# A change to a kernel

A Trainium2 kernel in raw Bass. Each change is traced through the code before it is run; then its result is given, and at the end why.

## The inputs

From the reference program:

~~~python
D_MODEL = 1024
BATCH = 1
SEQ = 1024
DEPTH = 2
GRID_W = 64
CTX_LEN = 256
HEAD_DIM = 64
RET_HEADS = D_MODEL // (2 * HEAD_DIM)
NA_HEADS = D_MODEL // (2 * HEAD_DIM)
RET_W = RET_HEADS * HEAD_DIM
NA_W = NA_HEADS * HEAD_DIM
MIX_W = RET_W + NA_W
AB_IN = 4 * RET_W + 3 * NA_W
RET_CHUNK = 128
RET_DECAY_BASE = 5.0
GN_EPS = 1e-5
NA_KH = 8
NA_KW = 16
SWA_HEADS = D_MODEL // HEAD_DIM
SWA_KV_HEADS = SWA_HEADS // 4
SWA_WINDOW = 128
SWA_BLOCK = 128
SWA_IN = (SWA_HEADS + 2 * SWA_KV_HEADS) * HEAD_DIM
ROPE_BASE = 10000.0
MOE_GROUPS = 4
MOE_EPG = 8
MOE_EXPERTS = MOE_GROUPS * MOE_EPG
MOE_TOPK = 2
MOE_FF = D_MODEL // 2
MOE_BLOCK = 128
NORM_EPS = 1e-6
NEG_INF = -1e30
kernel_name = 'hybrid_retention_natten_swa_hmoe_dit'
_drawn_inputs = setup_inputs
def setup_inputs(seed: int = 0) -> dict:
    key = jax.random.key(seed)
    ks = jax.random.split(key, 22)
    d = D_MODEL
    n_even, n_odd = (DEPTH + 1) // 2, DEPTH // 2
    nrm = lambda k, shape, s: jax.random.normal(k, shape, jnp.float32) * s
    decay = RET_DECAY_BASE + jnp.arange(RET_HEADS, dtype=jnp.float32)
    return {
        'x': nrm(ks[0], (BATCH, SEQ, d), 1.0),
        'c': nrm(ks[1], (BATCH, d), 1.0),
        'ctx': nrm(ks[2], (BATCH, CTX_LEN, d), 1.0),
        'c_ctx': nrm(ks[3], (d,), 1.0),
        'ada_w': nrm(ks[4], (DEPTH, d, 6 * d), 0.5 * d ** -0.5),
        'ada_b': nrm(ks[5], (DEPTH, 6 * d), 0.02),
        'norm_g': 1.0 + nrm(ks[6], (DEPTH, 2, d), 0.02),
        'final_g': 1.0 + nrm(ks[7], (d,), 0.02),
        'ab_w_in': nrm(ks[8], (n_even, d, AB_IN), d ** -0.5),
        'ab_w_out': nrm(ks[9], (n_even, MIX_W, d), MIX_W ** -0.5),
        'ret_decay': decay + nrm(ks[10], (n_even, 2, RET_HEADS), 0.1),
        'ret_gn': 1.0 + nrm(ks[11], (n_even, RET_W), 0.02),
        'na_rpb': nrm(ks[12], (n_even, NA_HEADS, 2 * NA_KH - 1, 2 * NA_KW - 1), 0.1),
        'swa_w_in': nrm(ks[13], (n_odd, d, SWA_IN), d ** -0.5),
        'swa_w_out': nrm(ks[14], (n_odd, SWA_HEADS * HEAD_DIM, d), (SWA_HEADS * HEAD_DIM) ** -0.5),
        'swa_sink': nrm(ks[15], (n_odd, SWA_HEADS), 0.5),
        'router_g_w': nrm(ks[16], (DEPTH, d, MOE_GROUPS), d ** -0.5),
        'router_g_b': nrm(ks[17], (DEPTH, MOE_GROUPS), 0.01),
        'router_e_w': nrm(ks[18], (DEPTH, d, MOE_EXPERTS), d ** -0.5),
        'router_e_b': nrm(ks[19], (DEPTH, MOE_EXPERTS), 0.01),
        'expert_w_gu': nrm(ks[20], (DEPTH, MOE_EXPERTS, d, 2 * MOE_FF), d ** -0.5),
        'expert_w_down': nrm(ks[21], (DEPTH, MOE_EXPERTS, MOE_FF, d), MOE_FF ** -0.5),
    }
def setup_inputs(seed=0):
    import zlib
    import numpy as np
    out = dict(_drawn_inputs(seed))
    spreads = {}
    factors = {'norm_g': 3.157,
     'final_g': 8.203,
     'ret_gn': 8.0,
     'na_rpb': 8.0,
     'swa_sink': 64.0,
     'router_g_b': 8.0,
     'router_e_b': 6.137}
    for name, (base, spread) in spreads.items():
        noise = np.random.default_rng([zlib.crc32(name.encode()), seed]).standard_normal(out[name].shape)
        drawn = base * np.exp(spread * noise) if base else spread * noise
        out[name] = __import__('jax').numpy.asarray(drawn.astype(out[name].dtype))
    for name, factor in factors.items():
        out[name] = (out[name] * factor).astype(out[name].dtype)
    return out
~~~

## The kernel

This version passes the check below. Parts that the changes do not touch are left out, as marked.

~~~python
import itertools
from contextlib import ExitStack
import numpy as np
import concourse.bass as bass
from concourse import mybir
ALU = mybir.AluOpType
ACT = mybir.ActivationFunctionType
AXX = mybir.AxisListType.X
F32 = mybir.dt.float32
I32 = mybir.dt.int32
P = 128
D = 1024
# ... lines 13 to 35 left out
C_ID, C_RF, C_RB, C_DI, C_TRI, C_ONE = 0, 128, 256, 384, 512, 640
# ... lines 37 to 44 left out
C_N = C_KEY + 32
# ... lines 46 to 106 left out
def program(nc, A, out):
    with ExitStack() as ctx:
# ... lines 109 to 116 left out
        cst = sb("cst", [P, C_N])
# ... lines 118 to 120 left out
        PS = ctx.enter_context(nc.psum_tensor("PS", [P, 8, 512], F32))
        def R(a, n):
            return ar[:, a:a + n]
        ident = cst[:, C_ID:C_ID + P]
# ... lines 125 to 253 left out
        class Moe:
# ... lines 255 to 283 left out
            def load(self, sp, i):
                x = self.pieces[i]
                if x["freed"] is not None:
                    f = self.pieces[x["freed"]]
                    sp.wait_ge(*done(f"{self.n}_" + dict(g="ga", u="gu", d="dn")[f["part"]], f["last"] + 1))
# ... lines 289 to 309 left out
        for before, after in (("ss1", "fin_ss"), ("n1_ms1", "fin_ms"), ("n1_rt1", "fin_rt"), ("xn1", "c1_xs")):
            share(("{}",), before, after, NT)
        for before, after in (("masks_in", "band_in1"), ("gain_in", "sink_in"), ("cos_in0", "cos_in1"), ("cos_in1", "fg_in")):
            share(("{}",), before, after, 16)
        for before, after in (("dec_ln", "dec_pos"), ("dec_pos", "dec_exp"), ("silu_c", "rpb_scaled")):
# ... lines 315 to 392 left out
        def ada_sp(sp):
# ... lines 394 to 396 left out
            sp.dma_start(cst[:, :], A["cst"]).then_inc(S("consts"), 16)
# ... lines 398 to 472 left out
        def ada_turn(pe, s):
# ... lines 474 to 478 left out
            for c in range(4):
                at = slice(32 * c, 32 * c + 2)
                for k in range(KC):
                    tr = nc.tensor.matmul(PS[32 * c:32 * c + 32, 4 + s, 2 * k:2 * k + 2],
                                          modrow[s][at].rearrange("s (p k) -> s k p", k=KC)[:, k, :], cst[at, C_ID + 32 * c:C_ID + 32 * c + 2],
# ... lines 484 to 509 left out
        def ada_dve(dve):
# ... lines 511 to 522 left out
            nc.vector.tensor_tensor(dec[:, 6], LGM, cst[:, C_PQ:C_PQ + 16], ALU.mult)
            nc.vector.tensor_tensor(dec[:, 7], LGM, cst[:, C_PK:C_PK + 16], ALU.mult)
            nc.vector.tensor_scalar(dec[:, 8], LGM, float(P), None, ALU.mult)
            for h in range(8):
                last = nc.vector.tensor_scalar(DM[:, h * P:h * P + P], cst[:, C_RF:C_RF + P], LGM[:, 2 * h:2 * h + 1], None, ALU.mult)
            ch(last)
            for h in range(8):
                d = DM[:, h * P:h * P + P]
                last = nc.vector.scalar_tensor_tensor(out=d, in0=cst[:, C_RB:C_RB + P], scalar=LGM[:, 2 * h + 1:2 * h + 2],
# ... lines 532 to 535 left out
            ch(nc.vector.tensor_tensor(DV, DV, bcast_mid(cst[:, C_DI:C_DI + P], 8), ALU.mult))
# ... lines 537 to 560 left out
                nc.scalar.activation(ssq[:, t:t + 1], ssq[:, t:t + 1], ACT.Sqrt).then_inc(S(f"n1_rt{l}"), 1)
            def evict(t):
                act.wait_ge(*done(f"n1_tr{l}", t + 1))
                s = 0 if t < XT else 1
                for k in range(KC // 2):
                    last = nc.scalar.activation(hT[l][:, k, t * P:t * P + P], PS[:, 2 * (t % 2) + k // 4, (k % 4) * P:(k % 4 + 1) * P],
                                                ACT.Identity, bias=colab[:, l, s, 0, k:k + 1], scale=colab[:, l, s, 1, k:k + 1])
                last.then_inc(S(f"n1_ea{l}"), 1)
            def ahead(t):
                if t < NT:
                    if l == 1:
                        act.wait_ge(*done("c0_x", t + 1))
                    squares(t)
                    root(t)
            ahead(0)
            ahead(1)
            if l == 0:
                act.wait_ge(*done("rpb_out", 16))
                act.wait_ge(*done("cols0", 2))
            else:
                act.wait_ge(*done("cols_in", 32))
            evict(0)
            def before(i):
                ahead(i + 2)
                if i + 1 < NT:
                    evict(i + 1)
                if l == 0 and i == 2 * NT:
                    for q in range(2):
                        act.wait_ge(*done(f"mod_out{q}", 16 * (ADA - 2)))
            proj_act(act, (pa, pc)[l], before=before)
        def n1_dve(dve, l):
            ch = chain(dve)
            def norm(t):
                r = ssq[:, t:t + 1]
                dve.wait_ge(*done(f"ss{l}", t + 1))
                nc.vector.tensor_scalar(r, r, 1.0 / D, EPS, ALU.mult, ALU.add).then_inc(S(f"n1_ms{l}"), 1)
                dve.wait_ge(*done(f"n1_rt{l}", t + 1))
                ch(nc.vector.reciprocal(r, r))
                if t >= 2:
                    dve.wait_ge(*done(f"n1_tr{l}", t - 1))
                nc.vector.tensor_scalar(xn[l][t % 2], n1_src(l, t), r, None, ALU.mult).then_inc(S(f"xn{l}"), 1)
            def evict(t):
                dve.wait_ge(*done(f"n1_tr{l}", t + 1))
                s = 0 if t < XT else 1
                for k in range(KC // 2, KC):
                    last = nc.vector.tensor_scalar(hT[l][:, k, t * P:t * P + P], PS[:, 2 * (t % 2) + k // 4, (k % 4) * P:(k % 4 + 1) * P],
                                                   colab[:, l, s, 1, k:k + 1], colab[:, l, s, 0, k:k + 1], ALU.mult, ALU.add)
                last.then_inc(S(f"n1_ed{l}"), 1)
            combine = cmb_tile(dve, 0)
            def ahead(t):
                if t < NT:
                    if l == 1:
                        combine(t)
                    norm(t)
            ahead(0)
            ahead(1)
            if l == 0:
                ada_evict(dve, 1)
                ada_columns(dve, 0)
                ada_columns(dve, 1)
                dve.wait_ge(*done("cols0", 2))
            else:
                dve.wait_ge(*done("cols_in", 32))
            evict(0)
            def before(i):
                ahead(i + 2)
                if i + 1 < NT:
                    evict(i + 1)
                if l == 0 and i % 2 and i < 2 * NT:
                    ada_evict(dve, 2 + i // 2)
                if i == (NT, 0)[l]:
                    dve.wait_ge(*done(f"cos_in{l}", 16))
            proj_dve(dve, (pa, pc)[l], before)
        def n1_pe(pe, l):
            def turn(t):
                pe.wait_ge(*done(f"xn{l}", t + 1))
                if t >= 2:
                    pe.wait_ge(*done(f"n1_ea{l}", t - 1))
                    pe.wait_ge(*done(f"n1_ed{l}", t - 1))
                xv = xn[l][t % 2].rearrange("p (m k) -> p k m", k=KC)
# ... lines 641 to 646 stand in the diff
                    turn(i + 1)
                if i < NT:
                    pe.wait_ge(*done(f"n1_ea{l}", i + 1))
                    pe.wait_ge(*done(f"n1_ed{l}", i + 1))
                if l == 0 and i % 2 and i < 2 * NT:
                    ada_product(pe, 2 + i // 2)
            proj_pe(pe, (pa, pc)[l], before)
        class Proj:
            def __init__(self, name, w, wring, kinds, l, before, stage=stages[TR + 2304], turned_banks=(6, 7)):
                self.stage, self.turned_banks = stage, turned_banks
                self.before = before
                self.name, self.w, self.ring, self.l = name, w, wring, l
                self.units, self.kinds = [], kinds
                n_act = n_dve = n_t = 0
                for c, (kind, col) in enumerate(kinds):
                    if kind in ("nk", "nq"):
                        for r, (at, n) in itertools.product(range(4), ((0, 512), (512, 512), (SEQ, CTX))):
                            n_act += 1
                            self.units.append(dict(c=c, kind=kind, t=3 * r + at // 512, r=r, at=at, n=n, rope=False, by_dve=False,
                                                   turned=False, j=n_t, ev=(f"{name}_ea", n_act)))
                        continue
                    for t in range(XT if kind in ("q0", "q1") else NT):
                        rope = kind in ("rk", "rq", "q0", "q1", "kv") and t < XT
                        by_dve = rope or kind == "kv"
                        turned = kind not in ("rv", "rg", "nv")
                        u = dict(c=c, kind=kind, t=t, rope=rope, by_dve=by_dve, turned=turned, j=n_t)
                        if by_dve:
                            n_dve += 1
                            u["ev"] = (f"{name}_ed", n_dve)
                        else:
                            n_act += 1
                            u["ev"] = (f"{name}_ea", n_act)
                        n_t += turned
                        self.units.append(u)
            def loaded(self, c):
                return 16 * (self.before[c % 2] + c // 2 + 1)
            def last_of(self, c):
                return max(i for i, u in enumerate(self.units) if u["c"] == c)
        pa = Proj("pa", A["ab_w_in"][0], Wring[0], [("rv", 1024), ("rk", 512), ("rq", 0), ("rg", 1536)], 0, (0, 0))
        pb = Proj("pb", A["ab_w_in"][0], Wring[0], [("nv", 3072), ("nk", 2560), ("nq", 2048)], 0, (2, 2))
        pc = Proj("pc", A["swa_w_in"][0], Wring[1], [("kv", 1024), ("q0", 0), ("q1", 512)], 1, (4, 3))
        for before, after in ((pa, pb), (pb, pc)):
            a, b = before.name, after.name
            share(("{}_mm",), a, b, len(before.units))
            share(("{}_tr", "{}_te"), a, b, sum(u["turned"] for u in before.units))
            share(("{}_ed",), a, b, sum(u["by_dve"] for u in before.units))
            share(("{}_ea",), a, b, sum(not u["by_dve"] for u in before.units))
        def proj_sp(sp, pr, chunks=None, after=None):
            for c, (kind, col) in enumerate(pr.kinds):
                if chunks is not None and c not in chunks:
                    continue
                if c >= 2:
                    sp.wait_ge(*done(f"{pr.name}_mm", pr.last_of(c - 2) + 1))
                elif after is not None:
                    sp.wait_ge(*done(f"{after.name}_mm", after.last_of(len(after.kinds) - 2 + c) + 1))
                sp.dma_start(pr.ring[c % 2], pr.w.rearrange("(p k) n -> p k n", k=KC)[:, :, col:col + 512])\
                    .then_inc(S(f"w_in{c % 2}"), 16)
        def proj_pe(pe, pr, before=None, after=None):
            n, stage, nb = pr.name, pr.stage, len(pr.turned_banks)
            def turn(u):
                sname, cnt = u["ev"]
                pe.wait_ge(*done(sname, cnt))
                if u["j"] >= nb:
                    pe.wait_ge(*done(f"{n}_te", u["j"] - nb + 1))
                st = stage[u["j"] % 2]
                for r in range(2 if u["kind"] == "kv" else 4):
                    tr = nc.tensor.transpose(PS[:, pr.turned_banks[u["j"] % nb], r * P:r * P + P], st[:, r * P:r * P + P], ident)
                if u["kind"] == "rk":
                    tr.then_inc(S(f"{n}_tr"), 1)
                    t = u["t"]
                    pe.wait_ge(*done("v2", t + 1))
                    if t >= 2:
                        pe.wait_ge(*done("kv_ev", t - 1))
                    for h in range(8):
                        q = 64 * (h % 2)
                        mm = nc.tensor.matmul(PS[q:q + 64, t % 2, (h // 2) * P:(h // 2 + 1) * P], st[:, h * 64:h * 64 + 64],
                                              v2[t % 2][:, 64 * 8 * (h % 2) + (h // 2) * P:][:, 0:P], start=True, stop=True)
                    mm.then_inc(S("kv_mm"), 1)
                else:
                    tr.then_inc(S(f"{n}_tr"), 1)
# ... lines 727 to 758 left out
        def proj_act(act, pr, before=None):
# ... lines 760 to 808 left out
        def proj_dve(dve, pr, before=None):
# ... lines 810 to 1037 left out
        def att_pe(pe, us, n):
# ... lines 1039 to 1049 left out
            def turn(i):
                for part, (at, w) in enumerate(turned_parts(us[i]["halves"][0]["n"])):
# ... lines 1052 to 1054 left out
                    for a, half in enumerate(us[i]["halves"]):
                        for c in range(half["n"] // P):
                            to = turned_at(a, half["n"]) + c * P
                            if at <= to < at + w:
                                tr = nc.tensor.transpose(turned_cols(to, P), xat[layer][2 * (i % 3) + a][:, c * P:c * P + P], ident)
# ... lines 1060 to 1102 left out
                b = 2 * (i % 3)
                ch(nc.vector.reciprocal(sums[:, b:b + 2], sums[:, b:b + 2]))
                for a, half in enumerate(us[i]["halves"]):
                    x = xat[layer][b + a][:, 0:half["n"]]
                    nc.vector.tensor_scalar(x, x, sums[:, b + a:b + a + 1], None, ALU.mult).then_inc(S(f"{n}_n"), 1)
            def leave(g):
                dve.wait_ge(*done(f"{n}_v", 2 * g + 2))
                src = PS[:, 7, 0:256].rearrange("p (r n) -> p r n", r=2)
                k, t = 2 * (g % (2 if layer == 0 else 4)), us[2 * g]["group"]
                if layer == 0 and t < XT:
                    dst = NO[:, k:k + 2, 0:SEQ].rearrange("p r (w c) -> p r c w", c=GRID_W)[:, :, 8 * t:8 * t + 8, :]
                    src = src.rearrange("p r (c w) -> p r c w", w=16)
                else:
                    dst = (NO if layer == 0 else AO)[:, k:k + 2, t * P:t * P + P]
                nc.vector.tensor_copy(dst, src).then_inc(S(f"{n}_o"), 1)
            if layer == 1:
                dve.wait_ge(*done("sink_in", 16))
                nc.vector.tensor_scalar(negs, negs, -1.0, None, ALU.mult).then_inc(S("negs"), 1)
                dve.wait_ge(*done("negs", 1))
            for i in range(len(us) + 4):
                if i >= 5 and i % 2:
                    leave((i - 5) // 2)
                if i < len(us):
                    soft(i)
                if 1 <= i <= len(us):
                    norm(i - 1)
        def att_act(act, us, n):
            layer = us[0]["layer"]
            def evict(i):
                for part, (at, w) in enumerate(turned_parts(us[i]["halves"][0]["n"])):
                    act.wait_ge(*done(f"{n}_t", 2 * i + part + 1))
                    if i >= 2 and part == 0:
                        act.wait_ge(*done(f"{n}_v", i - 1))
                    nc.scalar.activation(ptb[layer][i % 2][:, at:at + w], turned_cols(at, w), ACT.Copy).then_inc(S(f"{n}_pt"), 1)
            def exps(i):
                for a, half in enumerate(us[i]["halves"]):
                    b = 2 * (i % 3) + a
                    act.wait_ge(*done(f"{n}_bs", 2 * i + a + 1))
                    w = half["n"]
                    if us[i]["sink"] is not None:
                        act.wait_ge(*done(f"{n}_k", 2 * i + a + 1))
                        w += 1
                    x = xat[layer][b][:, 0:w]
                    nc.scalar.activation(x, x, ACT.Exp, bias=amx[:, b:b + 1], scale=-1.0, accum_out=sums[:, b:b + 1]).then_inc(S(f"{n}_e"), 1)
            for i in range(len(us) + 2):
                if i >= 2:
                    evict(i - 2)
                if i < len(us):
                    exps(i)
        def out_tiles(l):
            return ([8, 9] + list(range(XT))) if l == 0 else list(range(XT))
        def out_weights(sp, l):
            if l == 0:
                sp.dma_start(WO[l], A["ab_w_out"][0].rearrange("(k p) n -> p k n", p=P)).then_inc(S("o0_wo"), 16)
                return
            w = A["swa_w_out"][0].rearrange("(r j g d) n -> j d r g n", r=2, j=2, g=4)
            for j in range(2):
                for r in range(2):
                    sp.dma_start(WO[l][64 * j:64 * j + 64, 4 * r:4 * r + 4, :], w[j, :, r]).then_inc(S("o1_wo"), 16)
        def out_sp(sp, l):
            n = f"o{l}"
            with nc.allow_non_contiguous_dma("the router's weights, of few columns"):
                sp.dma_start(rw[:, :, 0:GRP], A["router_g_w"][l].rearrange("(k p) n -> p k n", p=P)).then_inc(S(f"{n}_w"), 16)
                sp.dma_start(rw[:, :, GRP:NLOG], A["router_e_w"][l].rearrange("(k p) n -> p k n", p=P)).then_inc(S(f"{n}_w"), 16)
            sp.dma_start(rb[:, 0:GRP], A["router_g_b"][l].partition_broadcast(P)).then_inc(S(f"{n}_w"), 16)
            sp.dma_start(rb[:, GRP:NLOG], A["router_e_b"][l].partition_broadcast(P)).then_inc(S(f"{n}_w"), 16)
            def load_rows(s):
                sp.dma_start(rows[:, 0:3, :], mod[l, s, 2 * D:5 * D].rearrange("(j n) -> j n", j=3).partition_broadcast(P))\
                    .then_inc(S(f"{n}_rows"), 16)
            if l == 0:
                load_rows(1)
                sp.dma_start(XR[:, XT:NT, :], A["ctx"][0].rearrange("(t p) n -> p t n", p=P)).then_inc(S("o0_ctx_in"), 16)
                sp.dma_start(XR[:, 0:XT, :], A["x"][0].rearrange("(t p) n -> p t n", p=P)).then_inc(S("o0_x_in"), 16)
            else:
                load_rows(0)
            moe = Moe(l)
            for i in range(3):
                moe.load(sp, i)
            for i, t in enumerate(out_tiles(l)):
                sp.wait_ge(*done(f"{n}_h2", 2 * i + 2))
# ... lines 1183 to 1188 stand in the diff
                if i >= 1:
                    pe.wait_ge(*done(f"{n}_me", i))
                for k in range(4):
                    tr = nc.tensor.transpose(PS[:, 0, k * P:k * P + P], RG[:, ts[i], k * P:k * P + P], ident)
                tr.then_inc(S(f"{n}_mt"), 1)
            def mixed(i, k):
                at = slice(ts[i] * P, ts[i] * P + P)
                if l == 1:
                    return AO[:, k, at]
                return mixT[i % 2][:, k, :] if k < 4 else NO[:, k - 4, at]
            def product(i, half):
                if l == 0:
                    pe.wait_ge(*done(f"{n}_me", i + 1))
                pe.wait_ge(*done(f"{n}_wo", 16 if l == 0 else 64))
                if i >= 1:
                    pe.wait_ge(*done(f"{n}_pe", 2 * (i - 1) + half + 1))
                for k in range(KC):
                    mm = nc.tensor.matmul(PS[:, 2 + half, :], mixed(i, k), WO[l][:, k, half * 512:half * 512 + 512],
                                          start=(k == 0), stop=(k == KC - 1))
                mm.then_inc(S(f"{n}_mm"), 1)
            def turn2(i):
                for half in range(2):
                    pe.wait_ge(*done(f"{n}_h2", 2 * i + half + 1))
                    if i >= 1:
                        pe.wait_ge(*done(f"{n}_he", 2 * (i - 1) + half + 1))
                    for k in range(4 * half, 4 * half + 4):
                        tr = nc.tensor.transpose(PS[:, 6 + half, (k % 4) * P:(k % 4 + 1) * P], h2[:, k * P:k * P + P], ident)
                    tr.then_inc(S(f"{n}_ht"), 1)
            def router(i):
                pe.wait_ge(*done(f"{n}_w", 64))
                pe.wait_ge(*done(f"{n}_he", 2 * i + 2))
                if i >= 1:
                    pe.wait_ge(*done(f"{n}_lg", i))
                for k in range(KC):
                    mm = nc.tensor.matmul(PS[:, 4, 0:NLOG], h2T[:, k, :], rw[:, k, :], start=(k == 0), stop=(k == KC - 1))
                mm.then_inc(S(f"{n}_r"), 1)
            def ranks(i):
                pe.wait_ge(*done(f"{n}_M", i + 1))
                if i >= 1:
                    pe.wait_ge(*done(f"{n}_rk", i))
                nc.tensor.matmul(PS[:, 5, 0:EXP], cst[:, C_TRI:C_TRI + P], MB, start=True, stop=False)
                nc.tensor.matmul(PS[:, 5, 0:EXP], cst[:, C_ONE:C_ONE + P], CC, start=False, stop=True).then_inc(S(f"{n}_rank"), 1)
            def places(i):
                pe.wait_ge(*done(f"{n}_pos", i + 1))
                for j in range(2):
                    mm = nc.tensor.matmul(PS[:, 1, 0:2 * EXP], onp[i % 2][j], rhs[i % 2][:, j, :],
                                          start=(i == 0 and j == 0), stop=(i == len(ts) - 1 and j == 1))
                mm.then_inc(S(f"{n}_acc"), 1)
            if l == 0:
                turn(0)
            for i in range(len(ts) + 2):
                if l == 0 and i + 1 < len(ts):
                    turn(i + 1)
                if i < len(ts):
# ... lines 1243 to 1254 stand in the diff
        def out_act(act, l):
            n, ts = f"o{l}", out_tiles(l)
            def evict_mix(i):
                act.wait_ge(*done(f"{n}_mt", i + 1))
                if i >= 2:
                    act.wait_ge(*done(f"{n}_mm", 2 * (i - 1)))
                nc.scalar.activation(mixT[i % 2].rearrange("p k n -> p (k n)"), PS[:, 0, :], ACT.Copy).then_inc(S(f"{n}_me"), 1)
            def square(i, half):
                act.wait_ge(*done(f"{n}_xh", 2 * i + half + 1))
                nc.scalar.activation(junk[:, half * 512:half * 512 + 512], XR[:, ts[i], half * 512:half * 512 + 512], ACT.Square,
                                     accum_out=hss[:, 2 * i + half:2 * i + half + 1]).then_inc(S(f"{n}_ss"), 1)
            def root(i):
                act.wait_ge(*done(f"{n}_ss", 2 * i + 2))
                act.wait_ge(*done(f"{n}_sb", i + 1))
                nc.scalar.activation(rstd[:, i:i + 1], hss[:, 2 * i + 1:2 * i + 2], ACT.Sqrt, bias=hbias[:, i:i + 1], scale=1.0 / D)\
                    .then_inc(S(f"{n}_rt"), 1)
            def evict_h2(i):
                if i >= 1:
                    act.wait_ge(*done(f"{n}_r", i))
                for half in range(2):
                    act.wait_ge(*done(f"{n}_ht", 2 * i + half + 1))
                    nc.scalar.activation(h2T[:, 4 * half:4 * half + 4, :].rearrange("p k n -> p (k n)"), PS[:, 6 + half, :], ACT.Copy)\
                        .then_inc(S(f"{n}_he"), 1)
            if l == 0:
                evict_mix(0)
                evict_mix(1)
            for i in range(len(ts)):
                square(i, 0)
                if i >= 1:
                    evict_h2(i - 1)
                square(i, 1)
                root(i)
                if l == 0 and i + 2 < len(ts):
                    evict_mix(i + 2)
            evict_h2(len(ts) - 1)
        def out_pool(pool, l):
            n, ts = f"o{l}", out_tiles(l)
            for i, t in enumerate(ts):
                pool.wait_ge(*done(f"{n}_rows", 32 if (l == 0 and i >= 2) else 16))
                for half in range(2):
                    c = slice(half * 512, half * 512 + 512)
                    pool.wait_ge(*done(f"{n}_xh", 2 * i + half + 1))
                    if i >= 1 and half == 0:
                        pool.wait_ge(*done(f"{n}_ht", 2 * i))
                        pool.wait_ge(*done(f"{n}_h2o", 16 * i))
                    nc.gpsimd.tensor_tensor(h2[:, c], XR[:, t, c], rows[:, 2, c], ALU.mult).then_inc(S(f"{n}_u"), 1)
        def out_dve(dve, l):
            n, ts = f"o{l}", out_tiles(l)
            ch = chain(dve)
            V = nc.vector
            iota, iom = cst[:, C_IO:C_IO + EXP], cst[:, C_IOM:C_IOM + EXP]
            def residual(i, half):
                t, c = ts[i], slice(half * 512, half * 512 + 512)
                dve.wait_ge(*done(f"{n}_mm", 2 * i + half + 1))
                V.tensor_tensor(tmpb[l][half], PS[:, 2 + half, :], rows[:, 0, c], ALU.mult).then_inc(S(f"{n}_pe"), 1)
                dve.wait_ge(*done(f"{n}_pe", 2 * i + half + 1))
                V.tensor_tensor(XR[:, t, c], XR[:, t, c], tmpb[l][half], ALU.add).then_inc(S(f"{n}_xh"), 1)
            def normed(i):
                dve.wait_ge(*done(f"{n}_rt", i + 1))
                r = rstd[:, i:i + 1]
                ch(V.reciprocal(r, r))
                for half in range(2):
                    c = slice(half * 512, half * 512 + 512)
                    dve.wait_ge(*done(f"{n}_u", 2 * i + half + 1))
                    V.scalar_tensor_tensor(out=h2[:, c], in0=h2[:, c], scalar=r, in1=rows[:, 1, c], op0=ALU.mult, op1=ALU.add)\
                        .then_inc(S(f"{n}_h2"), 1)
            def logits(i):
                dve.wait_ge(*done(f"{n}_r", i + 1))
                V.tensor_tensor(LG, PS[:, 4, 0:NLOG], rb, ALU.add).then_inc(S(f"{n}_lg"), 1)
                dve.wait_ge(*done(f"{n}_lg", i + 1))
            def first_max(x, width, m, e, q, c):
                ch(V.tensor_reduce(m, x, AXX, ALU.max))
                ch(V.tensor_scalar(q, x, m, -100.0, ALU.is_equal, ALU.mult))
                ch(V.tensor_tensor(c, q, iota[:, 0:width], ALU.add))
                ch(V.tensor_reduce(e, c, AXX, ALU.min))
            def choose(i):
                t = ts[i]
                e1, e2 = ej[:, 0, t:t + 1], ej[:, 1, t:t + 1]
                if i == 0:
                    ch(V.memset(CC, 0.0))
                first_max(LG[:, 0:GRP], GRP, gm, gi, eq4, c4)
                V.tensor_scalar(D4[:, t, :], LG[:, 0:GRP], gm, None, ALU.subtract)
                ch(V.tensor_scalar(eq, cst[:, C_IGM:C_IGM + EXP], gi, None, ALU.not_equal))
# ... lines 1338 to 1346 left out
            def place(i):
                t = ts[i]
# ... lines 1349 to 1357 left out
                for j, m in enumerate((M1, M2)):
                    V.tensor_scalar(onp[i % 2][j], cst[:, C_SL:C_SL + P], rj[:, j, t:t + 1], None, ALU.is_equal)
                    V.tensor_scalar(rhs[i % 2][:, j, 0:EXP], m, cst[:, C_TOK + t:C_TOK + t + 1], None, ALU.mult)
                    at = C_TOK + (j + 1) * NT + t
                    last = V.tensor_scalar(rhs[i % 2][:, j, EXP:2 * EXP], m, cst[:, at:at + 1], None, ALU.mult)
                last.then_inc(S(f"{n}_pos"), 1)
                dve.wait_ge(*done(f"{n}_pos", i + 1))
            for i, t in enumerate(ts):
# ... lines 1366 to 1378 left out
            last = len(ts) - 1
# ... lines 1380 to 1385 left out
        def slot_places(dve, ch, v, src, dst, kind, blocks, at):
# ... lines 1387 to 1390 left out
            ch(V.tensor_scalar(dmp[:, b], cst[:, C_IO:C_IO + blocks], float(P), cst[:, C_TOK:C_TOK + 1], ALU.mult, ALU.add))
# ... lines 1392 to 1397 left out
        def route_first(dve, l):
# ... lines 1399 to 1401 left out
            iota = cst[:, C_IO:C_IO + EXP]
# ... lines 1403 to 1408 left out
            ch(V.scalar_tensor_tensor(out=key, in0=cnt, scalar=float(EXP), in1=cst[:, C_KEY:C_KEY + EXP], op0=ALU.mult, op1=ALU.add))
# ... lines 1410 to 1420 left out
        def route_shift(pe, l):
            a, b, c = rank_bounds(l)
            pe.wait_ge(*done(f"r{l}_perm", 1))
            if PAIRS[l]:
                mm = nc.tensor.matmul(PS[64:128, 7, 0:a - 2], cst[:, C_ID:C_ID + 64], Vp[:, 2:a], start=True, stop=True)
            for j in range(MAINS[l]):
                mm = nc.tensor.matmul(PS[96:128, 7, 64 + j * (b - a):64 + (j + 1) * (b - a)], cst[:, C_ID + 32 * j:C_ID + 32 * j + 32],
# ... lines 1428 to 1452 left out
        def route_rest(dve, l):
# ... lines 1454 to 1473 left out
            ch(V.tensor_scalar(ci, ci, 7, None, ALU.arith_shift_right))
            ch(V.tensor_copy(t2, ci))
            ch(V.tensor_tensor_scan(cum, cst[:, C_ONE:C_ONE + EXP], t2, 0.0, ALU.mult, ALU.add))
            V.tensor_tensor(cprev, cum, t2, ALU.subtract)
            ov = OT.rearrange("p r e -> p (r e)")[:, 0:OVF * EXP].rearrange("p (b e) -> p b e", b=OVF)
            ch(V.tensor_tensor(ov, bcast_mid(cum, OVF), bcast_in(cst[:, C_IO:C_IO + OVF], EXP), ALU.is_le))
            ch(V.tensor_reduce(t1[:, 0:OVF], ov, AXX, ALU.add))
            ch(V.tensor_scalar(t1[:, 0:OVF], t1[:, 0:OVF], float(EXP - 1), None, ALU.min))
            ch(V.tensor_copy(ctl[:, 1:1 + OVF], t1[:, 0:OVF]))
            V.tensor_copy(ctl[:, 0:1], cum[:, EXP - 1:EXP]).then_inc(S(f"{n}_ctl"), 1)
        def route_act(act, l):
            n, nt = f"r{l}", tiles_of(l)
            act.wait_ge(*done(f"o{l}_M", nt))
            for a in (D4[:, 0:nt, :].rearrange("p t g -> p (t g)"), exd[:, 0:nt]):
                nc.scalar.activation(a, a, ACT.Exp).then_inc(S(f"{n}_wx"), 1)
        def weight_load(sp, l, part, e, buf):
            if part == "d":
                return sp.dma_start(buf, A["expert_w_down"][l, bass.ds(e, 1)].rearrange("e (p k) n -> p (e k n)", k=4))
            c = 0 if part == "g" else FF
            return sp.dma_start(buf.rearrange("p (k n) -> p k n", k=KC),
                                A["expert_w_gu"][l, bass.ds(e, 1)].rearrange("e (p k) n -> p (e k) n", k=KC)[:, :, c:c + FF])
        def block_product(out, lhsT, ws, k, cols, start, stop):
            for w, lo, hi in ws:
                wide = 32 if hi - lo == 96 else hi - lo
                for at, to in ((c, c + wide) for c in range(lo, hi, wide)):
                    mm = nc.tensor.matmul(out[at:to], lhsT[:, at:to], w[:, k, cols], start=start, stop=stop)
            return mm
        def rows_turned(s):
            for k in range(KC):
                tr = nc.tensor.transpose(PS[:, k // 4, (k % 4) * P:(k % 4 + 1) * P], hb[s].rearrange("p (m k) -> p k m", k=KC)[:, k, :], ident)
            return tr
        def gated_turned(s):
            for k in range(4):
                tr = nc.tensor.transpose(PS[:, 4, k * P:k * P + P], gub[s].rearrange("p (m k) -> p k m", k=4)[:, k, :], ident)
            return tr
        def gate_product(s, up, ws):
            for k in range(KC):
                mm = block_product(PS[:, 2 + up, :], hbT[s][:, k, :], ws, k, slice(0, FF), k == 0, k == KC - 1)
            return mm
        def down_product(s, ws):
            for c in range(2):
                for k in range(4):
                    mm = block_product(PS[:, 5 + c, :], guT[s][:, k, :], ws, k, slice(c * 512, c * 512 + 512), k == 0, k == 3)
            return mm
        down_out = PS[:, 5:7, :].rearrange("p b n -> p (b n)")
        def overflow(eng, l, body, first=None, last=None):
            eng.wait_ge(*done(f"r{l}_ctl", 1))
            count = eng.value_load(ctl[0:1, 0:1], min_val=0, max_val=OVF)
            with eng.If(count > 0):
                if first is not None:
                    first()
                with eng.Fori(0, OVF) as b:
                    with eng.If(count > b):
                        body(b)
                if last is not None:
                    last(count)
        def moe_pe(pe, l):
            moe, n = Moe(l), f"m{l}"
            nb = len(moe.blocks)
            def turn(b):
                pe.wait_ge(*done(f"{n}_hb{b % 2}", 16 * (b // 2 + 1)))
                if b >= 1:
                    pe.wait_ge(*done(f"{n}_hbT", b))
                rows_turned(b % 2).then_inc(S(f"{n}_tr"), 1)
            def gate(b):
                pe.wait_ge(*done(f"{n}_hbT", b + 1))
                if b >= 1:
                    pe.wait_ge(*done(f"{n}_silu", b))
                gate_product(b % 2, 0, moe.weights(pe, "g", b)).then_inc(S(f"{n}_ga"), 1)
            def up(b):
                if b >= 1:
                    pe.wait_ge(*done(f"{n}_mul", b))
                gate_product(b % 2, 1, moe.weights(pe, "u", b)).then_inc(S(f"{n}_gu"), 1)
            def turn_gu(b):
                pe.wait_ge(*done(f"{n}_mul", b + 1))
                if b >= 1:
                    pe.wait_ge(*done(f"{n}_guT", b))
                gated_turned(b % 2).then_inc(S(f"{n}_gt"), 1)
            def down(b):
                pe.wait_ge(*done(f"{n}_guT", b + 1))
# ... lines 1554 to 1560 stand in the diff
                    route_shift(pe, l)
                if b >= 1:
                    turn_gu(b - 1)
                if b + 1 < nb:
                    turn(b + 1)
                up(b)
                if b >= 1:
                    down(b - 1)
            turn_gu(nb - 1)
            down(nb - 1)
            o = f"v{l}"
            def first():
                pe.wait_ge(*done(f"{o}_dve", 1))
                pe.wait_ge(*done(f"{n}_y", nb))
                nt = tiles_of(l)
                for j in range(2):
                    for t in range(nt):
                        mm = nc.tensor.matmul(PS[:, 7, 0:2 * OVF], ovp[j][:, t, :], ovr[j][:, t, :],
                                              start=(j == 0 and t == 0), stop=(j == 1 and t == nt - 1))
                mm.then_inc(S(f"{o}_pe"), 1)
            def block(b):
                pe.wait_ge(*done(f"{o}_hb", 16 * b + 16))
                rows_turned(0).then_inc(S(f"{o}_pe"), 1)
                pe.wait_ge(*done(f"{o}_dve", 3 * b + 3))
                pe.wait_ge(*done(f"{o}_w", 48 * b + 48))
                gate_product(0, 0, [(R(piece_at[0], 4096).rearrange("p (k n) -> p k n", k=KC), 0, P)])
                gate_product(0, 1, [(R(piece_at[1], 4096).rearrange("p (k n) -> p k n", k=KC), 0, P)]).then_inc(S(f"{o}_pe"), 1)
                pe.wait_ge(*done(f"{o}_dve", 3 * b + 4))
                gated_turned(0).then_inc(S(f"{o}_pe"), 1)
                pe.wait_ge(*done(f"{o}_dve", 3 * b + 5))
                down_product(0, [(R(piece_at[2], 4096).rearrange("p (k n) -> p k n", k=4), 0, P)]).then_inc(S(f"{o}_pe"), 1)
            overflow(pe, l, block, first)
        def moe_act(act, l):
            n, nb = f"m{l}", n_blk[l]
            def silu(b):
                act.wait_ge(*done(f"{n}_ga", b + 1))
                if b >= 2:
                    act.wait_ge(*done(f"{n}_mul", b - 1))
                nc.scalar.activation(sg[b % 2], PS[:, 2, :], ACT.Silu).then_inc(S(f"{n}_silu"), 1)
            for b in range(nb):
                silu(b)
            o = f"v{l}"
            def block(b):
                act.wait_ge(*done(f"{o}_pe", 4 * b + 3))
                nc.scalar.activation(sg[0], PS[:, 2, :], ACT.Silu).then_inc(S(f"{o}_act"), 1)
            overflow(act, l, block)
            nc.scalar.activation(ssq[:, 15:16], cst[:, C_ONE:C_ONE + 1], ACT.Sqrt)
        ovm = R(SLOT0, NT * EXP).rearrange("p (t e) -> p t e", t=NT)
        ovx = R(SLOT0 + 320, NT * EXP).rearrange("p (t e) -> p t e", t=NT)
        ovs = [R(SLOT0 + 640 + 16 * i, NT) for i in range(6)]
        ovi = [R(SLOT0 + 736 + 16 * i, NT).bitcast(I32) for i in range(3)]
        ovb = R(SLOT0 + 784, NT * OVF).rearrange("p (t b) -> p t b", t=NT)
        ovp = [R(SLOT0 + 1024 + 1280 * j, NT * P).rearrange("p (t n) -> p t n", t=NT) for j in range(2)]
        ovr = [R(SLOT0 + 3584 + 400 * j, NT * 2 * OVF).rearrange("p (t b) -> p t b", t=NT) for j in range(2)]
        def overflow_places(dve, l):
            n, nt, o = f"m{l}", tiles_of(l), f"v{l}"
            ch = Chain(dve, f"{o}_chain")
            V = nc.vector
            dve.wait_ge(*done(f"{n}_dn", n_blk[l]))
            tc, tp, over, pp, bb, tmp = (a[:, 0:nt] for a in ovs)
            m, x = ovm[:, 0:nt, :], ovx[:, 0:nt, :]
            for j in range(2):
                e, r = ej[:, j, 0:nt], rj[:, j, 0:nt]
                ch(V.tensor_tensor(m, bcast_mid(cst[:, C_IOM:C_IOM + EXP], nt), bcast_in(e, EXP), ALU.is_equal))
                ch(V.tensor_tensor(x, m, bcast_mid(cap, nt), ALU.mult))
                ch(V.tensor_reduce(tc, x, AXX, ALU.add))
                ch(V.tensor_tensor(x, m, bcast_mid(cprev, nt), ALU.mult))
                ch(V.tensor_reduce(tp, x, AXX, ALU.add))
                ch(V.tensor_tensor(tc, r, tc, ALU.subtract))
                ch(V.tensor_scalar(over, tc, 0.0, None, ALU.is_ge))
                ch(V.scalar_tensor_tensor(out=tc, in0=tp, scalar=float(P), in1=tc, op0=ALU.mult, op1=ALU.add))
                ch(V.scalar_tensor_tensor(out=tc, in0=tc, scalar=1.0, in1=over, op0=ALU.add, op1=ALU.mult))
                ch(V.tensor_scalar(ovi[0][:, 0:nt], tc, -1.0, None, ALU.add))
                ch(V.tensor_scalar(ovi[1][:, 0:nt], ovi[0][:, 0:nt], 127, None, ALU.bitwise_and))
                ch(V.tensor_scalar(ovi[2][:, 0:nt], ovi[0][:, 0:nt], 7, None, ALU.arith_shift_right))
                ch(V.tensor_copy(pp, ovi[1][:, 0:nt]))
                ch(V.tensor_copy(bb, ovi[2][:, 0:nt]))
                ch(V.tensor_tensor(ovp[j][:, 0:nt, :], bcast_mid(cst[:, C_SL:C_SL + P], nt), bcast_in(pp, P), ALU.is_equal))
                ch(V.tensor_tensor(ovb[:, 0:nt, :], bcast_mid(cst[:, C_SL:C_SL + OVF], nt), bcast_in(bb, OVF), ALU.is_equal))
                for q in range(2):
                    at = C_TOK + (0 if q == 0 else j + 1) * NT
                    ch(V.tensor_tensor(ovr[j][:, 0:nt, q * OVF:q * OVF + OVF], ovb[:, 0:nt, :], bcast_in(cst[:, at:at + nt], OVF), ALU.mult))
# ... lines 1643 to 1759 left out
        def moe_sp_all(sp, l):
# ... lines 1761 to 1781 left out
            def last(count):
                sp.wait_ge(*done(f"{o}_yo", count * 16))
                with nc.allow_non_contiguous_dma("one column, so that the queue stands here until the rows have landed"):
                    sp.dma_start(okind, A["cst"][:, 0:1]).then_inc(S(f"{o}_w"), 16)
# ... lines 1786 to 1873 left out
        def _(sp):
# ... lines 1875 to 1932 left out
        def _(pe):
# ... lines 1934 to 1959 left out
        def _(act):
# ... lines 1961 to 1989 left out
        def _(dve):
# ... lines 1991 to 2020 left out
        def _(pool):
# ... lines 2022 to 2049 left out
def kernel(**inputs):
# ... lines 2051 to 2056 left out
    cst, band, rope = tables()
    for name, a in [(n, inputs[n]) for n in _INS] + [("cst", cst), ("band", band), ("rope", rope)]:
# ... lines 2059 to 2067 left out
~~~

## The check

Each version is built for the chip and then run in the instruction-level simulator with its race detector on. The run must end, and the outputs must be finite and agree with the reference within bounds. A version can fail by a data race, a semaphore race, a deadlock, NaN or inf, wrong values, a read of memory that it has not written, or a refusal by the build. The simulator fills memory that was never written with NaN and refuses most reads of bytes that still belong to an earlier tile.

## Change 1, to the kernel above

~~~diff
--- before.py
+++ after.py
@@ -641,6 +641,8 @@
                 for k in range(KC):
                     tr = nc.tensor.transpose(PS[:, 2 * (t % 2) + k // 4, (k % 4) * P:(k % 4 + 1) * P], xv[:, k, :], ident)
                 tr.then_inc(S(f"n1_tr{l}"), 1)
+            if l == 1:
+                running(18)
             turn(0)
             def before(i):
                 if i + 1 < NT:
@@ -1183,6 +1185,9 @@
                 sp.dma_start(h2d[t * P:t * P + P, :], h2).then_inc(S(f"{n}_h2o"), 16)
                 if l == 0 and i == 1:
                     load_rows(0)
+        def running(n):
+            for _ in range(n):
+                nc.tensor.matmul(PS[:, 0, :], ident, cst[:, 0:512], start=True, stop=True)
         def out_pe(pe, l):
             n, ts = f"o{l}", out_tiles(l)
             def turn(i):
@@ -1243,12 +1248,16 @@
                     product(i, 0)
                 if 1 <= i <= len(ts):
                     turn2(i - 1)
+                if i >= len(ts):
+                    running(3)
                 if i >= 2:
                     ranks(i - 2)
                 if i < len(ts):
                     product(i, 1)
                 if 1 <= i <= len(ts):
                     router(i - 1)
+                if i == len(ts) + 1:
+                    running(1)
                 if i >= 2:
                     places(i - 2)
             nc.tensor.matmul(PS[:, 5, 64:64 + EXP], cst[:, C_ONE:C_ONE + P], CC, start=True, stop=True).then_inc(S(f"r{l}_cnt"), 1)
@@ -1554,7 +1563,9 @@
                 if b >= 1:
                     pe.wait_ge(*done(f"{n}_y", b))
                 down_product(b % 2, moe.weights(pe, "d", b)).then_inc(S(f"{n}_dn"), 1)
+            running(6)
             turn(0)
+            running(1)
             for b in range(nb):
                 gate(b)
                 if b == 0:
~~~

### Trace

1. The hunks, in order.
- `n1_pe`: `running(18)` before `turn(0)` when `l == 1`; bank 0.
- New `running(n)`: n matmuls into `PS[:, 0, :]` from `ident` and `cst[:, 0:512]`, `start=True, stop=True`, no wait, no increment.
- `out_pe`: `running(3)` after `turn2` for `i >= len(ts)`; `running(1)` after `router` for `i == len(ts) + 1`.
- `moe_pe`: `running(6)` before `turn(0)`, `running(1)` after it.

2. Operands. The stationary operand is [128, 128] fp32 in SBUF, the moving one [128, 512] fp32; `C_ONE` = 640 shows `cst` is wider than 512 columns. The output is 512 fp32, 2048 bytes, exactly one bank. The DMA on `consts` fills all of `cst[:, :]`, and PE reads `ident` in layer 0's transposes before any call. `running` is defined later than `n1_pe` in the same scope but before the engine blocks call it. All of this is legal.

3. `out_pe`, l = 0: `len(ts)` = 10, i runs 0 to 11. The last `turn(9)` is issued at i = 8 and fills bank 0 with four transposes. ACT reads the bank in `evict_mix(9)` and brings `o0_me` to 10. Can `running(3)` at i = 10 overtake that read? `product(9, 0)` at i = 9 holds `pe.wait_ge(*done(f"{n}_me", i + 1))`, value 10, ahead of it. That wait closes it. The calls at i = 11 come later still. The open accumulation of `places` lies in bank 1, and the Trainium skill, "PSUM — Partial Sum Buffer", says a first matmul clears written-bits only in its own bank, so banks 1 and 5 keep theirs.

4. `out_pe`, l = 1: `len(ts)` = 8; calls at i = 8 and 9. No `turn` runs and `evict_mix` is skipped, so no printed reader of bank 0 exists here. Earlier attention readers of bank 0 are in lines left out.

5. `moe_pe`, `running(6)`: it follows `out_pe`, whose last printed matmul writes bank 5. The printed last reader of bank 0 is again `evict_mix(9)`, already awaited. Routing code between the two is left out.

6. `moe_pe`, `running(1)`. `turn(0)` waits on `m{l}_hb0` ≥ 16 and runs `rows_turned(0)`, which writes `PS[:, k // 4, (k % 4) * P:(k % 4 + 1) * P]`. For k = 0 to 3 that is bank 0, columns 0 to 511; k = 4 to 7 go to bank 1. The last transpose carries `.then_inc(S(f"{n}_tr"), 1)`, so `m0_tr` becomes 1. The next PE instruction is `running(1)`, which writes `PS[:, 0, :]`: the same 128 partitions and 512 columns.

7. Are those bytes still needed at that point? `gate(0)` waits `pe.wait_ge(*done(f"{n}_hbT", b + 1))` and reads `hbT[s][:, k, :]` from SBUF. PE cannot write SBUF, so another engine copies banks 0 and 1 into `hbT[0]`. The printed `moe_act` does only `silu` from bank 2; the copy itself is in lines left out. The protection of the banks is printed: the next writer, `turn(1)`, first holds `pe.wait_ge(*done(f"{n}_hbT", b))`, value 1. So bank 0 is occupied from `m0_tr` = 1 until `m0_hbT` = 1.

8. Does any wait keep `running(1)` out of that window? `running` has none, and the wait on `hbT` ≥ 1 belongs to `gate(0)`, one step after it. The matmul increments nothing, and the next PE increment after it, that of `gate(0)`, stands behind PE's own wait on `hbT` ≥ 1, so the copying engine cannot wait for it either. The same page states that matmuls start and complete in program order; this puts the write after the transposes, but gives no order against the copy released by `m0_tr`. A PE write and another engine's read of bank 0 are therefore unordered, on the same bytes. The page warns that two engines on one bank and quadrant at once collide and the reader gets wrong data. If the matmul lands first, chunks 0 to 3 of `hbT[0]` hold `cst[:, 0:512]` instead of block 0's token rows. The same pair recurs for l = 1.

9. `n1_pe`, l = 1, `running(18)`: it stands before the wait on `xn1` in `turn(0)`, so it relies on earlier waits. The last readers of banks 0 and 1 are the `hbT` copies: `gate(nb - 1)` waits for `hbT` = nb. In an overflow block, `3 * b + 3` on `v0_dve` is awaited after `rows_turned(0)` and before `gate_product`. The transposes of `turn(0)` then overwrite bank 0 in order, before `n1_tr1` releases the evictions. No printed conflict remains here.

10. Weighing. No semaphore count changes, so no wait is altered and no deadlock arises; the operands build. Steps 3, 5 and 9 close on printed waits. Steps 6 to 8 give a missing order that holds on every schedule, first met in layer 0's expert phase at block 0. Finite wrong values in that block's outputs would follow, but only at the final comparison. The race detector should report the unordered write and read of `PS[:, 0, :]` first. The forecast is a data race.

Verdict before the run: it fails with a data race (chance of passing: 3 in 100).

### Result

The version failed with a data race.

~~~text
PsumBankConflict: PSUM bank conflict (core 0): DVE READ(PS) and the earlier PE WRITE(PS) both use PSUM bank 0, partitions 0-31, and nothing orders them: the earlier instruction is PE instruction #2759 and engine DVE is only synchronized with PE instructions through #2758.
Prior Instruction I-6961 :  PE Matmult out=[dt.float32@PS_set:[[4096, 128], [1, 512]]] in=[dt.float32@cst_set:[[1086, 128], [1, 512]], dt.float32@cst_set:[[1086, 128], [1, 128]]] start_tensor_calc=True stop_tensor_calc=True tile_size=(128, 128) tile_position=(0, 0) 
Current Instruction I-17565 : DVE TensorCopy wait:S[m0_tr]>=1 out=[dt.float32@ar_set+37888:[[51456, 128], [1, 1024]]] in=[dt.float32@PS_set:[[4096, 128], [1, 1024]]]  update:S[m0_hbT]++1
~~~

## Trying a fix

Steps 6 to 8 found it: PE instruction #2759 (I-6961) is `running(1)` after `turn(0)`; the DVE copy I-17565 waits only for `m0_tr` ≥ 1, through #2758. Bank 2, unused until `gate(0)`, keeps the filler matmul inside the copy's wait; waiting for `hbT` first would not.

~~~diff
--- before.py
+++ after.py
@@ -1186,7 +1186,7 @@
                 if l == 0 and i == 1:
                     load_rows(0)
-        def running(n):
+        def running(n, bank=0):
             for _ in range(n):
-                nc.tensor.matmul(PS[:, 0, :], ident, cst[:, 0:512], start=True, stop=True)
+                nc.tensor.matmul(PS[:, bank, :], ident, cst[:, 0:512], start=True, stop=True)
         def out_pe(pe, l):
             n, ts = f"o{l}", out_tiles(l)
@@ -1566,5 +1566,5 @@
             running(6)
             turn(0)
-            running(1)
+            running(1, bank=2)
             for b in range(nb):
                 gate(b)
~~~

The copy reads banks 0 and 1 only. The last printed reader of bank 2 is `residual`, whose result PE awaited through `h2` in `turn2`. `gate(0)` then overwrites bank 2 with `k == 0` as start, and `silu` waits for `ga`, counted after it. No semaphore count changes. The risk is a left-out reader of bank 2, or a conflict at layer 1's 18 calls that this one hid; both look unlikely. Chance of passing: 88 in 100.

The patched version passed the check.

The run confirms that, under the simulator, a filler write to bank 2 at this point conflicts with nothing; the patched version was not run on a chip. The patch cures the fault and adds no wait. All of the change's filler matmuls stay, this one beside the copy. "Bank 2, unused until `gate(0)`" rests partly on routing lines left out, though the run found no conflict there.

## Why change 1 failed

The rule comes from the Trainium skill, "PSUM — Partial Sum Buffer": two engines must be kept apart by semaphore per bank and quadrant. In the passing kernel the next writer of bank 0, `turn(1)`, first waits `done(f"{n}_hbT", b)`.

A chip can be harmed too (not run): by that page a collision, where the two accesses overlap in time, raises an error and mostly gives the reader wrong data.

The trace in hindsight. Step 8 decided it, on steps 6 and 7, and all three hold. Step 7 inferred the copy from left-out lines; the message confirms it as a DVE `TensorCopy` that raises the count `turn(1)` waits for. It also gives `cst` 1086 columns, confirming step 2. Steps 4, 5 and 9 rested partly on left-out attention, routing and combine lines; the patched version keeps `running(18)`, `running(3)`, `running(6)` and the `out_pe` `running(1)` on bank 0 and passed, which settles those doubts for the simulator. Step 5 names `evict_mix(9)` as the printed last reader of bank 0, which is right for layer 0 only: in layer 1 `evict_mix` does not run, and the last printed readers there before `moe_pe` are the evictions of `n1_act`, which PE awaits through `n1_ea1`. The l = 1 recurrence in step 8 was not seen, since the failing run stopped in layer 0; the patched call covers both layers.

To carry over. When a filler matmul without waits is added to the PE stream, check its target bank at each call site: if another engine may still be reading or writing the quadrants of that bank which the filler writes, released by any earlier PE instruction, or if the bank holds data still to be read, the filler needs to be ordered after that use or to go to a bank that is free at that point.
